# A change to a kernel

A Trainium2 kernel in raw Bass. Each change is traced through the code before it is run; then its result is given, and at the end why.

## The inputs

From the reference program:

~~~python
D_MODEL = 2048
BATCH = 1
SEQ = 256
DEPTH = 1
GRID_W = 64
CTX_LEN = 256
GLA_HEADS = 4
GLA_DK = 128
GLA_DV = 256
GLA_KEY_WIDTH = GLA_HEADS * GLA_DK
GLA_VAL_WIDTH = GLA_HEADS * GLA_DV
GATE_RANK = 16
GATE_TAU = 16.0
CHUNK = 64
FOURIER_GROUPS = 4
FOURIER_GROUP_DIM = 256
FOURIER_WIDTH = FOURIER_GROUPS * FOURIER_GROUP_DIM
N_BRANCHES = 2
D_FF = 4 * D_MODEL
N_MOD = 6
EPS = 1e-6
POS_TEMP = 10000.0
IN_SPLIT_WIDTHS = (GLA_KEY_WIDTH, GLA_KEY_WIDTH, GLA_VAL_WIDTH, GLA_VAL_WIDTH,
                   GATE_RANK, GATE_RANK, FOURIER_WIDTH, N_BRANCHES * D_MODEL)
IN_WIDTH = (2 * GLA_KEY_WIDTH + 2 * GLA_VAL_WIDTH + 2 * GATE_RANK
            + FOURIER_WIDTH + N_BRANCHES * D_MODEL)
HEAD_DIM = 128
D_MIX = D_MODEL
W_A = 6 * HEAD_DIM
W_B = 6 * HEAD_DIM
N_POOL_GROUPS = 4
POOL_WINDOWS = (2, 4, 8, 16)
G_C = HEAD_DIM
W_C = N_POOL_GROUPS * G_C
D_IN_TOT = 3 * W_A + 2 * W_B + W_C
K_SHORT = 3
K_CONFORMER = 31
K_FFN = 3
D_FF_2 = 5632
RMS_EPS = 1e-6
def setup_inputs(seed=0):
    out = dict(first_inputs(seed))
    for name, value in second_inputs(seed + 1).items():
        if name != "x":
            out[name + "_2"] = value
    return out
def setup_inputs(seed=0):
    import zlib
    import numpy as np
    out = dict(_drawn_inputs(seed))
    spreads = {}
    factors = {'ctx': 3.048,
     'c_ctx': 4.659,
     'norm1_g': 2.803,
     'b_lr_f': 7.175,
     'b_lr_b': 8.0,
     'gla_norm_g': 7.379,
     'conv_b_bias_2': 5.937,
     'ln_b_bias_2': 8.0,
     'conv_ffn_bias_2': 6.973,
     'norm2_g': 4.602}
    for name, (base, spread) in spreads.items():
        noise = np.random.default_rng([zlib.crc32(name.encode()), seed]).standard_normal(out[name].shape)
        drawn = base * np.exp(spread * noise) if base else spread * noise
        out[name] = __import__('jax').numpy.asarray(drawn.astype(out[name].dtype))
    for name, factor in factors.items():
        out[name] = (out[name] * factor).astype(out[name].dtype)
    return out
~~~

## The kernel

This version passes the check below. Parts that the changes do not touch are left out, as marked.

~~~python
import concourse.bass as bass
from concourse import mybir
from contextlib import ExitStack
P = 128
D = 2048
NT = 256
KT = D // P
GC = 512
NSLOT = 4
MODS = 6
HEADS, DK, DV = 4, 128, 256
KEYW, VALW, RANK = HEADS * DK, HEADS * DV, 16
# ... lines 13 to 42 left out
LRW = 64
# ... lines 44 to 64 left out
def build(nc, ins, out):
# ... lines 66 to 69 left out
    with ctx:
        def sb(name, shape, dt=f32):
            return ctx.enter_context(nc.sbuf_tensor(name, shape, dt))
        def sem(name):
            return ctx.enter_context(nc.semaphore(name))
        def overlay(hold, nbytes, *tensors):
            made = []
            for group in tensors:
                with ExitStack() as own:
                    made += [own.enter_context(nc.sbuf_tensor(n, s, d)) for n, s, d in group]
            sb(hold, [P, nbytes // 4])
            return made
# ... lines 82 to 95 stand in the diff
        con = sb("con", [P, NCON])
        ones = sb("ones", [P, P])
        rstd = sb("rstd", [P, 2, NT])
        root = sb("root", [P, NT])
        eps = sb("eps", [P, 2])
        posr = sb("posr", [P, 8, 4])
        mpre = sb("mpre", [P, 2, 2, KT])
        mods = sb("mods", [P, 4 * KT])
        a2 = sb("a2", [P, KT])
# ... lines 105 to 111 stand in the diff
            [("lab", [P, 2, KEYW], f32), ("keb", [P, 2, KEYW], f32), ("tq", [P, 2, KEYW], f32),
             ("state", [P, 2, HEADS, DV], f32), ("dft", [P, 2, 2 * NT], f32),
             ("smid", [P, HEADS, DV], f32)],
            [("mh", [P, KT, NT], f32r), ("ml", [P, KT, NT], f32r)],
            [("hf", [P, KT, NT], f32)])
        (xT, kiT, qdT, sT, wlr, lrT, dec, con2, yfh, yfl, xT2) = overlay(
            "region_x", 16384,
            [("xT", [P, KT, NT], f32)],
            [("kiT", [P, HEADS * P], f32), ("qdT", [P, HEADS * P], f32), ("sT", [P, 2, HEADS * P], f32),
             ("wlr", [LRW, KEYW], f32), ("lrT", [LRW, 2 * NT], f32),
# ... lines 122 to 128 stand in the diff
            [("qn", [P, 2, KEYW], f32), ("kn", [P, 2, KEYW], f32), ("vn", [P, 2, VALW], f32),
             ("un", [P, 2, 1024], f32), ("ckn", [P, 2, KEYW], f32), ("cvn", [P, 2, VALW], f32)],
            [("oh", [P, 8, NT], f32r), ("ol", [P, 8, NT], f32r), ("sg", [P, 8, NT], f32),
             ("osb", [P, 2, VALW], f32), ("pbuf", [P, 2, 2 * NT], f32)],
# ... lines 133 to 139 stand in the diff
        sqb = macc[:, :, :].rearrange("p g n -> p (g n)")
        g1b = pbuf[:, :, :].rearrange("p t n -> p (t n)")
        ident = con[:, 0:P]
        fix_w = con[:, P:P + 64].rearrange("p (g t) -> p g t", g=4)
        pair_w = con[:, P + 64:P + 66]
# ... lines 145 to 148 left out
        tiles = lambda ap: ap.rearrange("p (t n) -> p t n", n=NT)
        pcol = lambda name, i=0, n=1: par[:, COL[name] + i:COL[name] + i + n]
        raw_full = [sem(f"raw_full{s}") for s in range(NWIDE)]
        acc_free = [sem(f"acc_free{i}") for i in range(2)]
        names = """hi_n lo_n used mod_used cz_ok c_in par_in con_in x_in ctx_in csig_ok csl_ok cv_ok xt_sb xn_ok ma_ok mo_ok mod_acc macc_n sgm_ok gate_out gate_in0 gate_in1 sg_in
            sq_ok ms_ok rt_ok rs_ok tm_ok t2_ok hi_ok lo_ok mod_a mod_b eps_ok gla_in dft_in mrow_ok
            mT_ps nat_v a_self v_self
            lr_one z_ps ln_ok la_ok cum_ps kexp_ok qexp_ok ke_ok qk_ok qkT_ps qkT_sb sc_ps sc_sb u_ps
            st_ok sm_ok dec_ok o_ok oss_ok ort_ok ons_ok oT_ps ot_ok ohi_ok olo_ok p_ps p_sb y_ps yhi_ok ylo_ok
            x2_sq x2_add x2_ps x2_rt gg_ok u_hi u_lo x4_sq x4_add x4_ps x4_rt x4_s r1_ok x1_ok
# ... lines 159 to 165 stand in the diff
            for i in range(slot, slot + n):
                if PREV[st.k] is not None:
                    c = STREAM[PREV[st.k]]
                    before = STREAM[:PREV[st.k] + 1]
# ... lines 170 to 172 left out
                    elif c == "m":
                        sp.wait_ge(S["mod_acc"], n_mod - EARLY)
                    elif c == "f":
# ... lines 176 to 178 left out
                sp.dma_start(raw_slot(st.k)[:, 0:cols], ins[name][i]).then_inc(raw_full[RING[st.k]], 16)
# ... lines 180 to 188 left out
        def hi_piece(act, st):
            k, j = PIECE[st.p]
            r = st.p % 4
            if j == 0:
                slot_in(act, k)
            if st.p >= 4:
                act.wait_ge(S["used"], st.p - 3)
            nc.scalar.activation(whi[:, r, :], raw_slot(k)[:, 2 * GC * j:2 * GC * (j + 1)], ACT.Copy)\
                .then_inc(S["hi_n"], 1)
            st.p += 1
        def lo_piece(dve, st):
            k, j = PIECE[st.p]
            while EARLY <= st.m < EARLY + LATE and MSLOT[st.m] < k:
                mod_acc(dve, st)
            r = st.p % 4
            dve.wait_ge(S["hi_n"], st.p + 1)
            nc.vector.tensor_tensor(wlo[:, r, :], raw_slot(k)[:, 2 * GC * j:2 * GC * (j + 1)],
                                    whi[:, r, :].bitcast(f32), ALU.subtract).then_inc(S["lo_n"], 1)
            st.p += 1
        def conv_hi(act, st, n=8, met=None):
# ... lines 209 to 211 left out
        def conv_lo(dve, st, n=8, met=None, behind=None):
# ... lines 213 to 217 left out
        def group_done(eng, st):
            eng.wait_ge(S["used"], st.e)
        def feature_piece(pe, st, i, hi, lo, k0, nkt=KT, w=GC):
            r = st.p % 4
            pe.wait_ge(S["lo_n"], st.p + 1)
            for k in range(2 * GC // w):
                kt = k0 + k
                for t in range(w // P):
                    dst = acc[i][:, t * NT:(t + 1) * NT]
                    cols = slice(k * w + t * P, k * w + (t + 1) * P)
                    begin = kt == 0 and t % 2 == 0
                    nc.tensor.matmul(dst, whi[:, r, cols], hi[:, kt, :], start=begin, stop=False,
                                     skip_group_check=True)
                    nc.tensor.matmul(dst, whi[:, r, cols], lo[:, kt, :], start=False, stop=False,
                                     skip_group_check=True)
                    last = nc.tensor.matmul(dst, wlo[:, r, cols], hi[:, kt, :], start=False,
# ... lines 234 to 241 stand in the diff
            pe.wait_ge(S["lo_n"], st.p + 1)
            for k in range(2):
                kt, cols = k0 + k, slice(k * GC, (k + 1) * GC)
                for bank, off, hi, lo, t0 in outs:
                    dst = bank[:, off:off + GC]
# ... lines 247 to 253 stand in the diff
            if st.f[i]:
                pe.wait_ge(acc_free[i], st.f[i])
            st.f[i] += evictions
        def mm_feature(pe, st, i, hi, lo, frees, nkt=KT, w=GC, ready=None, free=None, each=None):
            if free:
                pe.wait_ge(*free)
                st.f[i] += frees
            else:
                acc_wait(pe, st, i, frees)
            for k0 in range(0, nkt, 2 * GC // w):
                if ready and k0 % 4 == 0:
                    ready(k0 // 4)
                if each:
                    each(k0)
                feature_piece(pe, st, i, hi, lo, k0, nkt, w)
        def plain_group(pe, st, i, h, frees, each, between):
            acc_wait(pe, st, i, frees)
# ... lines 271 to 282 left out
        def mm_lr(pe, st, i):
            acc_wait(pe, st, i, 1)
            r = st.p % 4
            pe.wait_ge(S["lo_n"], st.p + 1)
            for kt in range(KT):
                cols = slice(kt * LRW, (kt + 1) * LRW)
# ... lines 289 to 314 left out
        def mod_row(dve, n):
# ... lines 316 to 318 left out
            nc.vector.tensor_copy(mrow[:, :], mp[1][:, n % 2 * GC:(n % 2 + 1) * GC]).then_inc(S["mrow_ok"], 1)
        def mod_out(dve, n):
# ... lines 321 to 323 left out
            bias = par[:, COL["b_mod"] + 4 * g:COL["b_mod"] + 4 * g + 4].rearrange("p (a t) -> p a t", a=1)
            out = mpre[:, :, :, :].rearrange("p v a k -> p v (a k)")[:, :, 4 * g:4 * g + 4]
            nc.vector.tensor_tensor(out, col, bias.to_broadcast([P, 2, 4]), ALU.add).then_inc(S["mo_ok"], 1)
        def mod_acc(dve, st):
# ... lines 328 to 335 left out
            for t in range(4):
                kt, part = 4 * s + t, raw_slot(k)[:, t * GC:(t + 1) * GC]
                if kt == 0:
                    ins = nc.vector.tensor_scalar(macc[:, g % 2, :], part, csl[:, 0:1], None, ALU.mult)
                else:
                    ins = nc.vector.scalar_tensor_tensor(macc[:, g % 2, :], part, csl[:, kt:kt + 1],
                                                         macc[:, g % 2, :], ALU.mult, ALU.add)
                if t < 3:
                    ins.then_inc(S["macc_n"], 1)
                    dve.wait_ge(S["macc_n"], 3 * n + t + 1)
                else:
                    ins.then_inc(S["mod_acc"], 1)
# ... lines 348 to 357 left out
        def late_out(dve, st, bank, p):
            for i, g in enumerate(range(st.t, late_groups(p))):
                dve.wait_ge(S["mT_ps"], 8 + late_groups(p))
                col = bank[:, 16 + 8 * i:24 + 8 * i].rearrange("p (t v) -> p t v", v=2)[:, :, 0:1]
                bias = pcol("b_mod", 4 * (8 + g), 4).rearrange("p (t v) -> p t v", v=1)
                out = mods[:, 4 * g:4 * g + 4].rearrange("p (t v) -> p t v", v=1)
                nc.vector.tensor_tensor(out, col, bias, ALU.add).then_inc(S["mo_ok"], 1)
# ... lines 365 to 375 left out
        F_FFN = [f + 11 + 6 for f in F_OUT2]
        def all_read(eng, counts):
            for i in range(2):
                eng.wait_ge(acc_free[i], counts[i])
# ... lines 380 to 390 left out
        def norm_squares(act, k, src, ready=None):
            for q in range(4):
                n = 4 * k + q
                if n >= 2:
                    act.wait_ge(S["ms_ok"], n - 1)
                if ready:
                    act.wait_ge(S[ready], q + 1)
                nc.scalar.activation(tiles(tmp[:, q % 2, :]), src[:, 4 * q:4 * q + 4, :], ACT.Square)\
                    .then_inc(S["sq_ok"], 1)
        def norm_quad(pe, k, bank, q):
# ... lines 401 to 404 left out
            last.then_inc(S["ms_ok"], 1)
        def norm_sums(pe, k, bank):
            for q in range(4):
                norm_quad(pe, k, bank, q)
        def norm_root(act, k, bank, n=D, e=0):
            act.wait_ge(S["ms_ok"], 4 * k + 4)
            if k:
                act.wait_ge(S["rs_ok"], k)
            nc.scalar.activation(root[:, :], bank[:, 0:NT], ACT.Sqrt, bias=eps[:, e:e + 1],
                                 scale=1.0 / n).then_inc(S["rt_ok"], 1)
        def norm_rstd(dve, k):
            dve.wait_ge(S["rt_ok"], k + 1)
            nc.vector.reciprocal(rstd[:, k % 2, :], root[:, :]).then_inc(S["rs_ok"], 1)
        def rbc(k, n=4):
            return rstd[:, k % 2:k % 2 + 1, :].to_broadcast([P, n, NT])
# ... lines 420 to 438 left out
        def apply_act(act, n0, jobs):
            for i, (hi, src, scale, shift, a, cnt) in enumerate(jobs):
# ... lines 441 to 445 left out
                for t in range(cnt):
                    kt = a + t
                    part = tmp[:, n % 2, t * NT:(t + 1) * NT]
                    last = nc.scalar.activation(part, part if src is None else src[:, kt, :], ACT.Identity,
                                                bias=shift(kt) if shift else 0.0, scale=scale(kt))
# ... lines 451 to 459 left out
        def _(sp):
            st = Turn()
            sp.dma_start(par[:, 0:2 * KT], ins["par"][:, 0:2 * KT]).then_inc(S["c_in"], 16)
            sp.dma_start(posr[:, :, :].rearrange("p k t -> p (k t)"), ins["posr"]).then_inc(S["x_in"], 16)
            sp.dma_start(posc[:, :, :].rearrange("p k t -> p (k t)"), ins["posc"]).then_inc(S["x_in"], 16)
            sp.dma_start(xT[:, :, :].rearrange("p t n -> p (t n)"), ins["xT"]).then_inc(S["x_in"], 16)
            load_mod(sp, st, 4)
            sp.dma_start(ctxT[:, :, :].rearrange("p t n -> p (t n)"), ins["ctxT"]).then_inc(S["ctx_in"], 16)
# ... lines 468 to 502 left out
            for c in range(3):
                pairs = min(4, FT // 4 - 4 * c)
                for p in range(pairs):
                    if c + p == 0:
                        load(sp, st, "w_up_2", FT, 2)
                    load(sp, st, "w_up_2", 4 * (4 * c + p))
                    if c + p == 0:
                        load(sp, st, "w_up_2", FT + 2, 2)
                    else:
# ... lines 512 to 520 stand in the diff
            pool.wait_ge(S["lo_ok"], 7)
            pool.dma_start(wlr[:, :], ins["wlr"]).then_inc(S["gla_in"], 16)
            pool.dma_start(con2[:, :], ins["con2"]).then_inc(S["gla_in"], 16)
            pool.wait_ge(S["nat_v"], 4)
            pool.dma_start(dft[:, :, :], ins["dft"].rearrange("(t p) n -> p t n", p=P))\
                .then_inc(S["dft_in"], 16)
            for f in range(2, FILL):
                pool.wait_ge(acc_free[(f + 1) % 2], F_FILL[(f + 1) % 2] - (FILL - 1 - f) // 2)
                pool.dma_start(gates[f - 2], stage[:, :]).then_inc(S["gate_out"], 16)
            pool.wait_ge(S["gate_out"], 16 * (FILL - 2))
            pool.dma_start(stage[:, :], gates[2]).then_inc(S["gate_in0"], 16)
            pool.wait_ge(S["p_ps"], 4)
            for g in range(2):
                pool.dma_start(sg[:, 4 * g:4 * g + 4, :].rearrange("p t n -> p (t n)"), gates[g])\
# ... lines 535 to 537 left out
            for j in range(2):
                pool.wait_ge(acc_free[j % 2], F_FILL[j % 2] + (3 * j + 1) // 2 + 1)
                pool.dma_start((stage[:, :], g1b)[j], gates[4 + j]).then_inc(S[f"gate_in{j}"], 16)
            pool.wait_ge(acc_free[0], F_FILL[0] + 4)
            pool.dma_start(posc2[:, :, :].rearrange("p k t -> p (k t)"), ins["posc"]).then_inc(S["x_back"], 16)
# ... lines 543 to 548 stand in the diff
            act.dma_start(con[:, :], ins["con"]).then_inc(S["con_in"], 16)
            st = Turn()
            def own(n):
                act.wait_ge(S["a_self"], n)
            act.wait_ge(S["c_in"], 16)
            nc.scalar.activation(csig[:, :, :], pcol("c", 0, 2 * KT).rearrange("p (v k) -> p v k", v=2),
                                 ACT.Sigmoid).then_inc(S["csig_ok"], 1)
            act.wait_ge(S["eps_ok"], 3)
            norm_squares(act, 0, xT, "xt_sb")
            norm_root(act, 0, acc[0])
            act.wait_ge(S["ctx_in"], 16)
            norm_squares(act, 1, ctxT)
# ... lines 561 to 579 left out
            def evict_ctx(i, dst):
                act.wait_ge(S["used"], st.e)
                src = mp[1 - i][:, :].rearrange("p (t n) -> p t n", t=2)
                nc.scalar.activation(dst, src, ACT.Copy).then_inc(acc_free[i], 1)
# ... lines 584 to 594 left out
            nc.scalar.activation(dst[32:32 + RANK], src[32:32 + RANK], ACT.Copy).then_inc(acc_free[0], 1)
            ticks = [0]
            def tick(count):
                for _ in range(count):
# ... lines 599 to 601 left out
                    if j == 7 and f >= 2:
# ... lines 603 to 608 left out
                        else:
                            out.then_inc(acc_free[(f + 1) % 2], 1)
# ... lines 611 to 613 left out
            for m, (src, d, t) in enumerate(SCANS):
# ... lines 615 to 620 left out
                nc.scalar.activation(tq[:, 0, :], tq[:, 0, :], ACT.Exp, scale=-1.0).then_inc(S["a_self"], 1)
                own(a_n + 2)
                a_n += 2
                nc.scalar.activation(tq[:, 0, :], tq[:, 0, :], ACT.Ln, bias=1.0).then_inc(S["ln_ok"], 1)
# ... lines 625 to 631 left out
                if src:
# ... lines 633 to 638 left out
                    for h in range(HEADS):
                        last = nc.scalar.activation(smid[:, h, :], state[:, d, h, :], ACT.Copy,
                                                    scale=dec[:, h, 1:2])
                    last.then_inc(S["sm_ok"], 1)
                tick(T_CUM[m])
                if src:
                    act.wait_ge(S["qkT_ps"], l + 1)
                    nc.scalar.activation(kiT[:, :], mp[0][:, GC:2 * GC], ACT.Copy).then_inc(S["qkT_sb"], 1)
# ... lines 647 to 679 left out
            for j in range(4):
# ... lines 681 to 684 left out
                nc.scalar.activation(tmp[:, 1, :], acc[i][:, :], ACT.Sigmoid).then_inc(acc_free[i], 1)
# ... lines 686 to 689 left out
            for g in range(0, 4):
                C(st)
                i = 1 - g % 2
                act.wait_ge(acc_free[i], F_FILL[i] + 6 + g // 2 + 1)
# ... lines 694 to 704 left out
            def mix_quad(g):
                act.wait_ge(acc_free[g % 2], F_MLP[g % 2] - 1 + g // 2)
# ... lines 707 to 718 left out
            for c in range(0, MLP_CHUNKS):
                for g in range(4):
# ... lines 721 to 723 left out
                    nc.scalar.activation(tmp[:, 0, :], acc[g % 2][:, :], ACT.Relu).then_inc(S["relu_ok"], 1)
# ... lines 725 to 733 left out
            nc.scalar.activation(root[:, :], mp[0][:, 0:NT], ACT.Sqrt, bias=eps[:, 0:1], scale=1.0 / D)\
                .then_inc(S["x4_rt"], 1)
            act.wait_ge(S["x4_s"], 1)
            nc.scalar.activation(root[:, :], sx[:, :], ACT.Sqrt, bias=eps[:, 0:1], scale=1.0 / D)\
                .then_inc(S["x4_rt"], 1)
# ... lines 739 to 742 left out
            nc.scalar.activation(uT[:, 24:30, :], uT[:, 24:30, :], ACT.Sigmoid).then_inc(S["bsig_ok"], 1)
# ... lines 744 to 749 left out
            nc.scalar.activation(mh[:, 0:TA, :], uT[:, 12:12 + TA, :], ACT.Copy).then_inc(S["mxh_ok"], 1)
            act.wait_ge(S["pool_ps"], 1)
            for t in range(TC):
                last = nc.scalar.activation(uT[:, 30 + t, :], mp[0][:, t * NT:(t + 1) * NT], ACT.Copy,
                                            scale=pcol("pool_scale_2", t))
            last.then_inc(S["pool_sb"], 1)
            act.wait_ge(S["pool_sb"], 1)
            nc.scalar.activation(mh[:, TA + TB:KT, :], uT[:, 30:34, :], ACT.Copy).then_inc(S["mxh_ok"], 1)
# ... lines 758 to 764 left out
            for t in range(TB):
                last = nc.scalar.activation(uT[:, 24 + t, :], uT[:, 24 + t, :], ACT.Identity,
                                            bias=pcol("ln_b_bias_2", t), scale=pcol("ln_b_gain_2", t))
# ... lines 768 to 772 left out
            nc.scalar.activation(mh[:, TA:TA + TB, :], uT[:, 24:30, :], ACT.Copy).then_inc(S["mxh_ok"], 1)
            for n in range(4):
                C(st)
                i = 1 - n % 2
                if n < 3:
                    act.wait_ge(acc_free[i], F_U[i] + n // 2 + 1)
# ... lines 779 to 782 left out
                else:
                    group_done(act, st)
                    act.wait_ge(S["yq_ps"], 2)
                    for half in range(2):
                        cols = slice(half * GC, (half + 1) * GC)
                        nc.scalar.activation(tmp[:, 1, cols], acc[i][:, cols], ACT.Square).then_inc(S["y_sq"], 1)
# ... lines 789 to 791 left out
                    act.wait_ge(acc_free[i], F_U[i] + n // 2 + 1)
                if n:
                    act.wait_ge(S["yy_ok"], n)
                for t in range(4):
                    last = nc.scalar.activation(um2[:, t, :], yT[:, 4 * n + t, :], ACT.Square,
                                                scale=pcol("norm_mix_post_2", 4 * n + t))
                last.then_inc(S["gy_sq"], 1)
            for i, (a, n) in enumerate(N2_JOBS):
                act.wait_ge(S["xm_ok"], i + 1)
                for kt in range(a, a + n):
                    last = nc.scalar.activation(hf[:, kt, :], xT2[:, kt, :], ACT.Copy,
                                                scale=pcol("norm_ffn_pre_2", kt))
                last.then_inc(S["hf_ok"], 1)
                act.wait_ge(S["hf_ok"], i + 1)
                nc.scalar.activation(hh[:, a:a + n, :], hf[:, a:a + n, :], ACT.Copy).then_inc(S["fh_ok"], 1)
            act.wait_ge(S["zz_ok"], 1)
            nc.scalar.activation(root[:, :], tmp[:, 0, 0:NT], ACT.Sqrt, bias=eps[:, 0:1], scale=1.0 / D)\
# ... lines 809 to 816 stand in the diff
                        col = 16 * c + 4 * p + t + FT * v
                        last = nc.scalar.activation(
                            up[:, t, :], um[:, t, :], ACT.Identity,
# ... lines 820 to 825 stand in the diff
                            .then_inc(S["gs_ok"], 1)
                    else:
# ... lines 828 to 833 stand in the diff
                for g in range(4):
# ... lines 835 to 847 stand in the diff
            seen = [0]
            def own(ins):
                ins.then_inc(S["v_self"], 1)
                seen[0] += 1
                dve.wait_ge(S["v_self"], seen[0])
            dve.sem_inc(S["tap_ok"], 1)
            nc.vector.memset(ones[:, :], 1.0).then_inc(S["eps_ok"], 1)
            nc.vector.memset(eps[:, 0:1], EPS).then_inc(S["eps_ok"], 1)
            nc.vector.memset(eps[:, 1:2], LN_EPS).then_inc(S["eps_ok"], 1)
            dve.wait_ge(S["csig_ok"], 1)
            dve.wait_ge(S["cz_ok"], 1)
            nc.vector.tensor_tensor(cv[:, :, 0:2], pcol("c", 0, 2 * KT).rearrange("p (v k) -> p k v", v=2),
                                    csig[:, :, :].rearrange("p v k -> p k v"), ALU.mult).then_inc(S["cv_ok"], 1)
            nc.vector.tensor_tensor(csl[:, :], pcol("c", 0, KT), csig[:, 0, :], ALU.mult).then_inc(S["csl_ok"], 1)
# ... lines 862 to 872 left out
            def scaled(v, part):
                dve.wait_ge(S["rs_ok"], v + 1)
                for q in range(4):
                    x = part[:, 4 * q:4 * q + 4, :]
                    nc.vector.tensor_tensor(x, x, rbc(v), ALU.mult).then_inc(S["xn_ok"], 1)
# ... lines 878 to 915 left out
            def evict(i, dst):
                group_done(dve, st)
                src = acc[i][:, :].rearrange("p (t n) -> p t n", t=2)
                nc.vector.tensor_copy(dst, src).then_inc(acc_free[i], 1)
            group_done(dve, st)
            nc.vector.tensor_scalar(qn[:, :, :], acc[0][:, :].rearrange("p (t n) -> p t n", t=2),
                                    float(DK) ** -0.5, None, ALU.mult).then_inc(acc_free[0], 1)
# ... lines 923 to 934 left out
            def tick(count):
                for _ in range(count):
# ... lines 937 to 942 left out
                    elif j == 7 and f < 4:
                        dve.wait_ge(S["sgm_ok"], f - 1)
                        nc.vector.tensor_tensor(stage[:, :], acc[i][:, :], stage[:, :], ALU.mult)\
                            .then_inc(acc_free[i], 1)
            tick(T_FIRST)
            for m, (src, d, t) in enumerate(SCANS):
# ... lines 949 to 974 left out
                if src and d == 0:
                    nc.vector.tensor_copy(osb[:, t, :], mp[0][:, :]).then_inc(S["o_ok"], 1)
# ... lines 977 to 1133 left out
            for g in range(0, 2):
                for b in range(2):
                    if g + b:
                        C(4)
                        for kt in range(16 * (2 * g + b - 1) // 3, 16 * (2 * g + b) // 3):
                            nc.vector.scalar_tensor_tensor(xT2[:, kt, :], xT2[:, kt, :], pcol("final_norm_g", kt),
                                                           rstd[:, 0, :], ALU.mult, ALU.mult).then_inc(S["x1_ok"], 1)
# ... lines 1141 to 1144 left out
            def tap(i, sh):
# ... lines 1146 to 1148 left out
                if sh == KCONV:
                    dve.wait_ge(S["tap_ok"], done + KCONV + 1)
                    ins = nc.vector.tensor_tensor(tile(24), cacc[:, 0, :], cacc[:, 1, :], ALU.add)
                else:
# ... lines 1153 to 1155 left out
                    if sh == 0:
                        ins = nc.vector.tensor_scalar(part, x, w, par[:, ds(COL["conv_b_bias_2"] + i, 1)],
                                                      ALU.mult, ALU.add)
                    elif sh == 1:
                        nc.vector.memset(cacc[:, 1, 0:1], 0.0)
                        ins = nc.vector.tensor_scalar(part, x[:, 0:NT - 1], w, None, ALU.mult)
                    else:
                        ins = nc.vector.scalar_tensor_tensor(part, x[:, 0:NT - sh], w, part, ALU.mult, ALU.add)
                ins.then_inc(S["tap_ok"], 1)
            def taps(g, n0):
                piece = [0]
                def add():
# ... lines 1168 to 1252 left out
            for n in range(4):
# ... lines 1254 to 1258 left out
                nc.vector.tensor_copy(yT[:, 4 * n:4 * n + 4, :], tiles(acc[i][:, :])).then_inc(acc_free[i], 1)
                dve.wait_ge(acc_free[i], F_U[i] + n // 2 + 1)
# ... lines 1261 to 1271 left out
            for i, (a, n) in enumerate(N2_JOBS):
# ... lines 1273 to 1277 left out
                last.then_inc(S["xm_ok"], 1)
# ... lines 1279 to 1281 left out
            fold(yy, um2, False, "yy_ok")
            for i, (a, n) in enumerate(N2_JOBS):
                dve.wait_ge(S["fh_ok"], i + 1)
                nc.vector.tensor_tensor(hl[:, a:a + n, :], hf[:, a:a + n, :], hh[:, a:a + n, :].bitcast(f32),
                                        ALU.subtract).then_inc(S["fl_ok"], 1)
            dve.wait_ge(S["zz_ps"], 1)
            r, z = rstd[:, 0, :], tmp[:, 0, 0:NT]
            own(nc.vector.tensor_tensor(z, mp[1][:, GC:GC + NT], r, ALU.mult))
            own(nc.vector.scalar_tensor_tensor(z, mp[1][:, 0:NT], 2.0, z, ALU.mult, ALU.add))
            own(nc.vector.tensor_tensor(z, z, r, ALU.mult))
            nc.vector.tensor_tensor(z, z, sx[:, :], ALU.add).then_inc(S["zz_ok"], 1)
            dve.wait_ge(S["zz_rt"], 1)
# ... lines 1294 to 1307 stand in the diff
                        for t in range(4):
                            col = COL["conv_ffn_w_2"] + 2 * FT * (2 - sh) + 16 * c + 4 * p + t + FT * v
                            y = up[:, t, sh:NT]
                            last = nc.vector.scalar_tensor_tensor(
                                y, um[:, t, 0:NT - sh], par[:, ds(col, 1)], y,
                                ALU.mult, ALU.add)
                        if sh == 1:
# ... lines 1315 to 1320 stand in the diff
                            .then_inc(S["gu_ok"], 1)
                    else:
                        dve.wait_ge(S["gu_ok"], n + 1)
                        dve.wait_ge(S["cd_ok"], 2 * n + 2)
                        nc.vector.tensor_tensor(tiles(tmp[:, 1, :]), up1[:, :, :], up2[:, :, :], ALU.mult)\
                            .then_inc(S["gm_ok"], 1)
                        dve.wait_ge(S["fhi_ok"], n + 1)
# ... lines 1328 to 1339 stand in the diff
                    ffn_pair(st, c, p, 4 * c + p)
# ... lines 1341 to 1368 stand in the diff
            pe.wait_ge(S["cv_ok"], 1)
            pe.wait_ge(S["eps_ok"], 3)
            pe.wait_ge(S["con_in"], 16)
            for n in range(2):
                for s in range(4):
                    mod_slot(pe, st)
                    norm_quad(pe, n, (acc[0], mp[0])[n], s)
# ... lines 1376 to 1378 left out
            for i, evictions in ((0, 1), (1, 2)):
                acc_wait(pe, st, i, evictions)
# ... lines 1381 to 1406 left out
            for i in range(2):
                acc_wait(pe, st, i, 2)
                for k0 in range(0, KT, 2):
                    token_piece(pe, st, i, k0, mp[1 - i])
                    if i == 1 and k0 == 2:
                        pe.wait_ge(acc_free[0], st.f[0])
# ... lines 1413 to 1415 left out
            def tick(count):
                for _ in range(count):
# ... lines 1418 to 1420 left out
                    if j == 0:
                        acc_wait(pe, st, i, 1)
# ... lines 1423 to 1430 left out
            for i in range(2):
                pe.wait_ge(acc_free[i], evicted[i])
            stc = 0
            for m, (src, d, t) in enumerate(SCANS):
# ... lines 1435 to 1460 left out
                if src:
# ... lines 1462 to 1469 left out
                    for h in range(HEADS):
                        cols = slice(h * P, (h + 1) * P)
# ... lines 1472 to 1535 left out
            for j in range(4):
                for n, (hi, lo, nkt) in enumerate(((hh, hl, KT), (yfh, yfl, 8), (oh, ol, 8))):
                    if j == 0 and n == 2:
                        pe.wait_ge(S["olo_ok"], 2)
                    mm_feature(pe, st, (3 * j + n + 1) % 2, hi, lo, 1, nkt=nkt,
                               ready=None if j + n else o_turned)
# ... lines 1542 to 1552 left out
            def n2_ready(k0):
                pe.wait_ge(S["lo_ok"], 9 + (k0 // 2 if k0 < 4 else 1 + k0 // 4))
            for c in range(0, MLP_CHUNKS):
# ... lines 1556 to 1560 left out
                for g in range(4):
                    mm_feature(pe, st, g % 2, mh, ml, 1, free=(S["rsq_ok"], 4 * c + g + 3) if g < 2 else None,
                               ready=(lambda s: pe.wait_ge(S["hid_ok"], 4 * c + s + 1)) if g == 0 else None)
# ... lines 1564 to 1566 left out
            def u_ready(q):
                pe.wait_ge(S["u_lo"], q + 1)
                if q == 3:
                    pe.wait_ge(S["x4_add"], 6)
                    ones_sum(pe, mp[0][:, 0:NT], tmp[:, 0, :], True, True)
                    ones_sum(pe, mp[0][:, GC:GC + NT], stage[:, :], True, True).then_inc(S["x4_ps"], 1)
# ... lines 1573 to 1583 left out
            pe.wait_ge(S["x4_rt"], 2)
# ... lines 1585 to 1607 left out
            def hf_each(kt):
                for i, (a, n) in enumerate(N2_JOBS):
                    if kt == a:
                        pe.wait_ge(S["hf_ok"], i + 1)
            def zz_sums(s):
                if s == 3:
                    for k, total, sem in ((0, xy, "xy_ok"), (1, yy, "yy_ok")):
# ... lines 1615 to 1620 left out
            def split(s):
                pe.wait_ge(S["fl_ok"], 2 + s)
            def ffn(st, c, pairs, slots):
                for p in range(pairs):
                    for v in range(2):
# ... lines 1626 to 1648 stand in the diff
    same = (t[:, None] // HALF) == (t[None, :] // HALF)
    s, q = t[:, None], t[None, :]
    tau = np.float32(1 / 16)
    con = np.zeros((P, NCON), np.float32)
    con[:, P + 64:P + 66] = np.arange(P)[:, None] % 32 == np.arange(2)
    con[:, 0:P] = np.eye(P)
    con2 = np.zeros((P, 6 * P + 4), np.float32)
# ... lines 1656 to 1674 left out
    posc = lay(np.concatenate([np.sin(ec), np.cos(ec)], -1).astype(np.float32))
    return {"con": con, "con2": con2, "dft": dft, "posr": posr, "posc": posc}
def slots(w, width=GC):
# ... lines 1678 to 1680 left out
def kernel(**inputs):
# ... lines 1682 to 1685 left out
    arrays = dict(constants())
# ... lines 1687 to 1689 left out
    for name in ("w_mod", "w_fourier_out", "w_gla_out", "w_out", "w_mlp_in", "w_mlp_out", "w_out_2", "w_up_2",
                 "w_down_2"):
        arrays[name] = slots(w[name])
    win = w["w_in"]
    arrays["w_in"] = slots(np.concatenate([win[:, C_K:C_GOUT], win[:, C_Q:C_K], win[:, C_U:C_GFFT],
                                           win[:, C_GOUT:C_LR], win[:, C_GFFT:]], 1))
    lr = np.zeros((D, LRW), np.float32)
    lr[:, 0:RANK], lr[:, 32:32 + RANK] = win[:, C_LR:C_LR + RANK], win[:, C_LR + RANK:C_U]
    arrays["w_lr_in"] = lr.reshape(KT, P, LRW).transpose(1, 0, 2).reshape(1, P, KT * LRW)
    wlr = np.zeros((LRW, KEYW), np.float32)
    for d, part in enumerate("fb"):
        wlr[32 * d:32 * d + RANK] = w["w_lr_" + part]
        wlr[32 * d + RANK] = x["b_lr_" + part][0]
    arrays["wlr"] = wlr
    win2 = w["w_in_2"]
# ... lines 1705 to 1710 stand in the diff
    ins = {k: nc.dram_tensor(f"in_{k}", a.shape, mybir.dt.from_np(a.dtype), kind="ExternalInput").ap()
           for k, a in arrays.items()}
    out = nc.dram_tensor("out", (NT, D), mybir.dt.float32, kind="ExternalOutput").ap()
    build(nc, ins, out)
    r = run(nc, [{f"in_{k}": a for k, a in arrays.items()}], core_ids=[0])
    return r.results[0]["out"].reshape(1, NT, D)
~~~

## The check

Each version is built for the chip and then run in the instruction-level simulator with its race detector on. The run must end, and the outputs must be finite and agree with the reference within bounds. A version can fail by a data race, a semaphore race, a deadlock, NaN or inf, wrong values, a read of memory that it has not written, or a refusal by the build. The simulator fills memory that was never written with NaN and refuses most reads of bytes that still belong to an earlier tile. The race detector takes semaphore waits and drains, with what follows from them, as order. Queue order serves between TensorE's matmuls and transposes, except in the row-tile case below; on another engine it does not order a compute instruction's write after an earlier compute instruction's read, whatever the distance. It also counts as data races, when nothing orders them, two engines on one PSUM bank and 32-partition quadrant, reads included; two matmuls from different row tiles of one tiling mode into one bank and quadrant; and two Pool instructions in which different Q7 cores both read or both write the same 16 partitions, the cores being counted from each operand's start partition. A wait on an engine's compute instruction covers its earlier compute instructions. Most reads of SBUF or PSUM bytes last written under another tensor's name are refused, padding included.

## Change 1, to the kernel above

~~~diff
--- before.py
+++ after.py
@@ -82,14 +82,13 @@
         raw = sb("raw", [P, NSLOT, 4 * GC])
         whi = sb("whi", [P, 4, 2 * GC], f32r)
         wlo = sb("wlo", [P, 4, 2 * GC], f32r)
-        hh = sb("hh", [P, KT, NT], f32r)
-        hl = sb("hl", [P, KT, NT], f32r)
         tmp = sb("tmp", [P, 2, 4 * NT])
-        (mrow, cv, posc, macc, stage, _, posc2) = overlay(
+        (mrow, cv, posc, macc, stage, _, posc2, post) = overlay(
             "region_s", 8192,
             [("mrow", [P, GC], f32), ("cv", [P, KT, 32], f32), ("posc", [P, 8, 64], f32)],
             [("macc", [P, 2, GC], f32), ("stage", [P, 4 * NT], f32)],
-            [("hold_macc", [P, 2, GC], f32), ("posc2", [P, 8, 64], f32)])
+            [("hold_macc", [P, 2, GC], f32), ("posc2", [P, 8, 64], f32)],
+            [("post", [P, D], f32)])
         csl = sb("csl", [P, KT])
         pw = sb("pw", [P, TC, P])
         par = sb("par", [P, NPARAM])
@@ -105,7 +104,10 @@
         gg = sb("gg", [P, KT])
         fixed = sb("fixed", [P, 4, 16])
         oss = sb("oss", [P, 2, 2 * HEADS])
-        sx = sb("sx", [P, NT])
+        (hh, hl, xN, gN) = overlay(
+            "region_h", 32768,
+            [("hh", [P, KT, NT], f32r), ("hl", [P, KT, NT], f32r)],
+            [("xN", [P, 2, D], f32), ("gN", [P, 2, D], f32)])
         (ch, cl, lab, keb, tq, state, dft, smid, mh, ml, hf) = overlay(
             "region_a", 32768,
             [("ch", [P, KT, NT], f32r), ("cl", [P, KT, NT], f32r)],
@@ -122,7 +124,7 @@
              ("dec", [P, HEADS, 2], f32), ("con2", [P, 6 * P + 4], f32)],
             [("yfh", [P, 8, NT], f32r), ("yfl", [P, 8, NT], f32r)],
             [("xT2", [P, KT, NT], f32)])
-        (ctxT, csig, raw2, qn, kn, vn, un, ckn, cvn, oh, ol, sg, osb, pbuf, uT, cacc, yT, up1, up2, um1, um2, xy, yy, outn) = overlay(
+        (ctxT, csig, raw2, qn, kn, vn, un, ckn, cvn, oh, ol, sg, osb, pbuf, uT, cacc, yT, up1, up2, um1, um2, xy, yy, yN) = overlay(
             "region_b", 36864,
             [("ctxT", [P, KT, NT], f32),
              ("csig", [P, 2, KT], f32), ("raw2", [P, NWIDE - NSLOT, 4 * GC], f32)],
@@ -133,7 +135,9 @@
             [("uT", [P, UT, NT], f32), ("cacc", [P, 2, NT], f32)],
             [("yT", [P, KT, NT], f32), ("up1", [P, 4, NT], f32), ("up2", [P, 4, NT], f32),
              ("um1", [P, 4, NT], f32), ("um2", [P, 4, NT], f32), ("xy", [P, 2 * NT], f32), ("yy", [P, 2 * NT], f32)],
-            [("outn", [P, 2, D], f32)])
+            [("yN", [P, 2, D], f32)])
+        sx = sb("sx", [P, NT])
+        fss = sb("fss", [P, 3, 2, 4])
         gates = nc.dram_tensor("gates", [6, P, 4 * NT], f32, kind="Internal").ap()
         acc = [ctx.enter_context(nc.psum_tensor(f"acc{i}", [P, 4 * NT], f32)) for i in range(2)]
         mp = [ctx.enter_context(nc.psum_tensor(f"mp{i}", [P, 4 * NT], f32)) for i in range(2)]
@@ -159,7 +163,7 @@
             mt_ok mhi_ok mlo_ok x_back relu_ok rsq_ok hhi_ok hid_ok
             bsig_ok tap_ok a_ok mxh_ok mxl_ok pooled_ok pool_ps pool_sb pw_in ln_d ln_sq ln_ps ln_rt
             ln_z ln_sg vt_ok ct_ok cd_ok gs_ok gm_ok fhi_ok fid_ok gate_ok tap2_ok gu_ok f_used y_sq yq_ps y_rt gy_sq xy_ok yy_ok zz_ps zz_ok zz_rt
-            xm_ok hf_ok fh_ok fl_ok out_ps out_sb stored""".split()
+            xm_ok hf_ok fh_ok fl_ok post_in xt_ps xn_sb yf_sq gn_ok ss_ok ss_rt out_ok stored""".split()
         S = {n: sem(n) for n in names}
         block = ctx.enter_context(nc.Block())
         def load(sp, st, name, slot, n=4, cols=4 * GC):
@@ -234,8 +238,8 @@
                                             stop=kt == nkt - 1, skip_group_check=True)
             last.then_inc(S["used"], 1)
             st.p += 1
-        def token_piece(pe, st, i, k0, ctx_bank):
-            outs = [(acc[i], 0, hh, hl, 0), (acc[i], GC, hh, hl, P)]
+        def token_piece(pe, st, i, k0, ctx_bank, both=(hh, hl), nkt=KT):
+            outs = [(acc[i], 0, *both, 0), (acc[i], GC, *both, P)]
             if ctx_bank:
                 outs += [(ctx_bank, 0, ch, cl, 0), (ctx_bank, GC, ch, cl, P)]
             r = st.p % 4
@@ -247,7 +251,7 @@
                     nc.tensor.matmul(dst, hi[:, kt, t0:t0 + P], whi[:, r, cols], start=kt == 0, stop=False)
                     nc.tensor.matmul(dst, hi[:, kt, t0:t0 + P], wlo[:, r, cols], start=False, stop=False)
                     last = nc.tensor.matmul(dst, lo[:, kt, t0:t0 + P], whi[:, r, cols], start=False,
-                                            stop=kt == KT - 1)
+                                            stop=kt == nkt - 1)
             last.then_inc(S["used"], 1)
             st.p += 1
         def acc_wait(pe, st, i, evictions):
@@ -512,9 +516,12 @@
                         load(sp, st, "w_up_2", 4 * (FT // 4 + 4 * c + p))
                 for g in range(4):
                     load(sp, st, "w_down_2", 11 * g + 4 * c, pairs)
-            sp.wait_ge(S["out_sb"], 4)
-            sp.dma_start(out.rearrange("(t p) d -> p t d", p=P), outn[:, :, :]).then_inc(S["stored"], 16)
-            sp.wait_ge(S["stored"], 16)
+            for n in range(8):
+                t, g = n // 4, n % 4
+                sp.wait_ge(S["out_ok"], n + 1)
+                sp.dma_start(out[t * P:(t + 1) * P, g * GC:(g + 1) * GC], gN[:, t, g * GC:(g + 1) * GC])\
+                    .then_inc(S["stored"], 16)
+            sp.wait_ge(S["stored"], 128)
         @block.gpsimd
         def _(pool):
             nc.gpsimd.memset(cv[:, :, :], 0.0).then_inc(S["cz_ok"], 1)
@@ -543,6 +550,8 @@
             pool.wait_ge(acc_free[1], F_FILL[1] + 6)
             pool.dma_start(xT2[:, :, :].rearrange("p t n -> p (t n)"), ins["xT"]).then_inc(S["x_back"], 16)
             pool.dma_start(pw[:, :, :].rearrange("p g d -> p (g d)"), ins["pool_w_2"]).then_inc(S["pw_in"], 16)
+            pool.wait_ge(S["x4_rt"], 1)
+            pool.dma_start(post[:, :], ins["post"]).then_inc(S["post_in"], 16)
         @block.scalar
         def _(act):
             act.dma_start(par[:, 2 * KT:NPARAM], ins["par"][:, 2 * KT:NPARAM]).then_inc(S["par_in"], 16)
@@ -809,8 +818,13 @@
                 .then_inc(S["zz_rt"], 1)
             def ffn_pair(st, c, p, n):
                 for v in range(2):
+                    if n < v:
+                        C(st, 7, met=8)
+                    elif n:
+                        st.e += 8
                     if n + v:
-                        C(st)
+                        group_done(act, st)
+                        hi_piece(act, st)
                     act.wait_ge(acc_free[v], F_OUT2[v] + n + 2 * c + 1)
                     up, um = ((up1, um1), (up2, um2))[v]
                     for t in range(4):
@@ -820,6 +834,8 @@
                             bias=par[:, ds(COL["conv_ffn_bias_2"] + col, 1)],
                             scale=par[:, ds(COL["conv_ffn_w_2"] + 4 * FT + col, 1)])
                     last.then_inc(S["ct_ok"], 1)
+                    if n + v:
+                        hi_piece(act, st)
                     act.wait_ge(S["cd_ok"], 2 * n + v + 1)
                     if v == 0:
                         nc.scalar.activation(tiles(tmp[:, 0, :]), up1[:, :, :], ACT.Sigmoid)\
@@ -828,6 +844,8 @@
                         act.wait_ge(S["gm_ok"], n + 1)
                         nc.scalar.activation(mh[:, 4 * p:4 * p + 4, :], tiles(tmp[:, 1, :]), ACT.Copy)\
                             .then_inc(S["fhi_ok"], 1)
+                    if n + v:
+                        C(st, 6, met=0)
             for c in range(0, 2):
                 for p in range(4):
                     ffn_pair(st, c, p, 4 * c + p)
@@ -835,13 +853,26 @@
                     C(st)
             for p in range(3):
                 ffn_pair(st, 2, p, 8 + p)
+            def squares(g):
+                act.wait_ge(acc_free[g % 2], F_FFN[g % 2] - 1 + g // 2)
+                if g >= 2:
+                    act.wait_ge(S["yf_sq"], g - 1)
+                for t in range(2):
+                    last = nc.scalar.activation(tmp[:, g % 2, t * GC:(t + 1) * GC], yN[:, t, g * GC:(g + 1) * GC], ACT.Square,
+                                                accum_out=fss[:, 0, t, g:g + 1])
+                last.then_inc(S["yf_sq"], 1)
             for g in range(4):
                 C(st, 6)
-            all_read(act, F_FFN)
-            norm_squares(act, 2, yT)
-            act.wait_ge(S["ms_ok"], 12)
-            nc.scalar.activation(root[:, :], mp[0][:, 0:NT], ACT.Sqrt, bias=eps[:, 0:1], scale=1.0 / D)\
-                .then_inc(S["rt_ok"], 1)
+                if g:
+                    squares(g - 1)
+                act.wait_ge(S["xt_ps"], g + 1)
+                nc.scalar.activation(xN[:, :, g * GC:(g + 1) * GC],
+                                     mp[g % 2][:, :].rearrange("p (t n) -> p t n", t=2), ACT.Copy)\
+                    .then_inc(S["xn_sb"], 1)
+            squares(3)
+            act.wait_ge(S["ss_ok"], 1)
+            nc.scalar.activation(fss[:, 2, :, 0], fss[:, 1, :, 0], ACT.Sqrt, bias=eps[:, 0:1], scale=1.0 / D)\
+                .then_inc(S["ss_rt"], 1)
         @block.vector
         def _(dve):
             st = Turn()
@@ -1294,14 +1325,19 @@
             own(nc.vector.reciprocal(rstd[:, 1, :], root[:, :]))
             def ffn_pair(st, c, p, n):
                 for v in range(2):
+                    if n < v:
+                        C(7, met=8)
+                    elif n:
+                        st.e += 8
                     if n + v:
-                        C()
                         group_done(dve, st)
                     else:
                         dve.wait_ge(S["f_used"], 4)
                     up, um = ((up1, um1), (up2, um2))[v]
                     nc.vector.tensor_tensor(um[:, :, :], tiles(acc[v][:, :]), rbc(1), ALU.mult)\
                         .then_inc(acc_free[v], 1)
+                    if n + v:
+                        lo_piece(dve, st)
                     dve.wait_ge(acc_free[v], F_OUT2[v] + n + 2 * c + 1)
                     dve.wait_ge(S["ct_ok"], 2 * n + v + 1)
                     for sh in (1, 2):
@@ -1315,6 +1351,8 @@
                             last.then_inc(S["tap2_ok"], 1)
                             dve.wait_ge(S["tap2_ok"], 2 * n + v + 1)
                     last.then_inc(S["cd_ok"], 1)
+                    if n + v:
+                        lo_piece(dve, st)
                     if v == 0:
                         dve.wait_ge(S["gs_ok"], n + 1)
                         nc.vector.tensor_tensor(up1[:, :, :], up1[:, :, :], tiles(tmp[:, 0, :]), ALU.mult)\
@@ -1328,12 +1366,15 @@
                         nc.vector.tensor_tensor(ml[:, 4 * p:4 * p + 4, :], tiles(tmp[:, 1, :]),
                                                 mh[:, 4 * p:4 * p + 4, :].bitcast(f32), ALU.subtract)\
                             .then_inc(S["fid_ok"], 1)
-            def down_add(g, n):
-                y = yT[:, 4 * g:4 * g + 4, :]
-                if n < 4:
-                    ins = nc.vector.tensor_copy(y, tiles(acc[g % 2][:, :]))
+                    if n + v:
+                        C(6, met=0)
+            def down_add(c, g):
+                y = yN[:, :, g * GC:(g + 1) * GC]
+                src = acc[g % 2][:, :].rearrange("p (t n) -> p t n", t=2)
+                if c == 0:
+                    ins = nc.vector.tensor_copy(y, src)
                 else:
-                    ins = nc.vector.tensor_tensor(y, tiles(acc[g % 2][:, :]), y, ALU.add)
+                    ins = nc.vector.tensor_tensor(y, src, y, ALU.add)
                 ins.then_inc(acc_free[g % 2], 1)
             for c in range(0, 2):
                 for p in range(4):
@@ -1341,28 +1382,32 @@
                 for g in range(4):
                     C()
                     group_done(dve, st)
-                    down_add(g, 4 * c + g)
+                    down_add(c, g)
             for p in range(3):
                 ffn_pair(st, 2, p, 8 + p)
+            dve.wait_ge(S["post_in"], 16)
             for g in range(4):
                 C(6)
                 group_done(dve, st)
-                down_add(g, 8 + g)
-            all_read(dve, F_FFN)
-            dve.wait_ge(S["rt_ok"], 3)
-            own(nc.vector.reciprocal(rstd[:, 0, :], root[:, :]))
-            for q in range(4):
-                own(nc.vector.tensor_tensor(tiles(tmp[:, q % 2, :]), yT[:, 4 * q:4 * q + 4, :], rbc(0), ALU.mult))
-                for t in range(4):
-                    x = xT2[:, 4 * q + t, :]
-                    last = nc.vector.scalar_tensor_tensor(x, tmp[:, q % 2, t * NT:(t + 1) * NT],
-                                                          pcol("norm_ffn_post_2", 4 * q + t), x, ALU.mult, ALU.add)
-                last.then_inc(S["vt_ok"], 1)
-            for q in range(4):
-                dve.wait_ge(S["out_ps"], q + 1)
-                nc.vector.tensor_copy(outn[:, :, 4 * q * P:(4 * q + 4) * P],
-                                      mp[q % 2][:, :].rearrange("p (t n) -> p t n", t=2))\
-                    .then_inc(S["out_sb"], 1)
+                cols = slice(g * GC, (g + 1) * GC)
+                y = yN[:, :, cols]
+                nc.vector.tensor_tensor(y, acc[g % 2][:, :].rearrange("p (t n) -> p t n", t=2), y, ALU.add)\
+                    .then_inc(acc_free[g % 2], 1)
+                dve.wait_ge(acc_free[g % 2], F_FFN[g % 2] - 1 + g // 2)
+                nc.vector.tensor_tensor(gN[:, :, cols], y,
+                                        post[:, cols].rearrange("p (a n) -> p a n", a=1).to_broadcast([P, 2, GC]),
+                                        ALU.mult).then_inc(S["gn_ok"], 1)
+            dve.wait_ge(S["yf_sq"], 4)
+            nc.vector.tensor_reduce(fss[:, 1, :, 0], fss[:, 0, :, :], mybir.AxisListType.X, ALU.add)\
+                .then_inc(S["ss_ok"], 1)
+            dve.wait_ge(S["ss_rt"], 1)
+            own(nc.vector.reciprocal(fss[:, 1, :, 1], fss[:, 2, :, 0]))
+            dve.wait_ge(S["gn_ok"], 4)
+            dve.wait_ge(S["xn_sb"], 4)
+            for n in range(8):
+                t, cols = n // 4, slice(n % 4 * GC, (n % 4 + 1) * GC)
+                nc.vector.scalar_tensor_tensor(gN[:, t, cols], gN[:, t, cols], fss[:, 1, t, 1:2], xN[:, t, cols],
+                                               ALU.mult, ALU.add).then_inc(S["out_ok"], 1)
         @block.tensor
         def _(pe):
             st = Turn()
@@ -1626,23 +1671,24 @@
                         if c + p + v:
                             mm_feature(pe, st, v, hh, hl, 1, ready=split if c + p == 0 else None)
                 for g in range(4):
-                    mm_feature(pe, st, g % 2, mh, ml, 1, nkt=4 * slots,
-                               ready=(lambda s: pe.wait_ge(S["fid_ok"], 4 * c + s + 1)) if g == 0 else None)
-            for c in range(0, 2):
-                ffn(st, c, 4, 4)
-            ffn(st, 2, 3, 3)
-            norm_sums(pe, 2, mp[0])
-            for q in range(4):
-                pe.wait_ge(S["vt_ok"], q + 1)
+                    acc_wait(pe, st, g % 2, 1)
+                    for k0 in range(0, 4 * slots, 2):
+                        if g == 0 and k0 % 4 == 0:
+                            pe.wait_ge(S["fid_ok"], 4 * c + k0 // 4 + 1)
+                        token_piece(pe, st, g % 2, k0, None, (mh, ml), 4 * slots)
+                        if c == 2 and k0 == 4:
+                            x_turn(g)
+            def x_turn(q):
                 if q >= 2:
-                    pe.wait_ge(S["out_sb"], q - 1)
-                elif q == 0:
-                    pe.wait_ge(S["rt_ok"], 3)
+                    pe.wait_ge(S["xn_sb"], q - 1)
                 for t in range(2):
                     for f in range(4):
                         last = nc.tensor.transpose(mp[q % 2][:, t * GC + f * P:t * GC + (f + 1) * P],
                                                    xT2[:, 4 * q + f, t * P:(t + 1) * P], ident)
-                last.then_inc(S["out_ps"], 1)
+                last.then_inc(S["xt_ps"], 1)
+            for c in range(0, 2):
+                ffn(st, c, 4, 4)
+            ffn(st, 2, 3, 3)
 def constants():
     import numpy as np
     t = np.arange(P)
@@ -1705,6 +1751,7 @@
     arrays["w_in_2"] = np.concatenate([slots(win2[:, C2_B:]), slots(win2[:, 0:4 * GC]),
                                        slots(win2[:, 4 * GC:C2_B], NT)])
     arrays["pool_w_2"] = x["pool_w_2"].reshape(TC, P, P).transpose(1, 0, 2).reshape(P, TC * P)
+    arrays["post"] = np.broadcast_to(x["norm_ffn_post_2"].reshape(1, D), (P, D))
     arrays["par"] = np.concatenate([x[name].reshape(n, P) for name, n in PROWS]).T
     arrays = {k: np.ascontiguousarray(a) for k, a in arrays.items()}
     nc = bacc.Bacc("TRN2", target_bir_lowering=False, num_devices=1)
~~~

### Trace

1. Hunks in order.
 - hh and hl move into `region_h` with xN and gN; post joins `region_s`; yN replaces outn; sx moves; fss is added.
 - Semaphores: out_ps and out_sb go; post_in, xt_ps, xn_sb, yf_sq, gn_ok, ss_ok, ss_rt and out_ok come.
 - `token_piece` gains `both` and `nkt`.
 - The store becomes eight DMAs from gN, and Pool loads post.
 - `ffn_pair` on ACT and DVE spreads its conversions.
 - The down projection becomes token-major, into yN.
 - The last norm uses accumulated squares.
 - PE turns xT2 through mp during the last chunk.
 - The host adds `arrays["post"]`.

2. Space. xN and gN are 2*2048*4 = 16384 bytes each, 32768 together, the old size of hh plus hl. post is 2048*4 = 8192, exactly `region_s`. yN is 16384 of 36864. Only fss grows the total, by 96 bytes. yN lies on yT's 16384 bytes and stops before up1, so up1, up2, um1 and um2 survive its writes.

3. Does yN overwrite a live yT? Its first write is `tensor_copy(y, src)` at c = 0, g = 0. ACT's yT squares end in gy_sq. The chain to the FFN (xm_ok, hf_ok, fh_ok, zz_ok) follows the update of xT2. By c = 0 DVE has passed four ct_ok waits on ACT, which cover ACT's earlier reads. Each yN element is first written by the copy, then added to. Between chunks DVE waits `acc_free[v], F_OUT2[v] + n + 2 * c + 1`, which covers its own previous yN writes.

4. xN and gN over hh and hl. ACT writes xN after `xt_ps`, which PE raises inside the c = 2 down groups, after every up matmul in PE order. DVE writes gN after `group_done` on a down group, so hh and hl have no reader left. ACT reads neither any more, and DVE's last hl write is its own and was consumed through fl_ok.

5. post over mrow, cv, posc, macc, stage and posc2. Pool waits `x4_rt` >= 1. PE's last printed stage read is `ones_sum(pe, mp[0][:, GC:GC + NT], stage[:, :], ...)`, which raises x4_ps, and the ACT root that raises x4_rt reads that round's mp[0]. No later printed line reads stage, macc or sqb. The wait just before that root is left out, and so are any later uses in the convolution part. DVE reads post after `post_in` 16, the full count of one DMA.

6. `token_piece`, last chunk: nkt = 12, k0 = 0..10, six pieces. kt runs 0..11 and stop falls at 11. Outputs are acc[i] columns 0..511 and 512..1023, one bank each, with a start at kt = 0 in each. The stationary operand is mh[:, kt, t0:t0+128]; the moving one is 512 columns of whi. That gives tokens by features, matching the [P, 2, GC] view. Per acc there are 11 up evictions and 6 down ones, so F_FFN still holds.

7. Do the conversion counts close? First trip n = 0, v = 1: `C(st, 7, met=8)`, then `group_done` on eight pieces. An up group has 16/2 = 8 pieces. Seven suffice only if one piece is already converted. The load order puts `w_up_2`, FT, 2 slots ahead of the plain v = 0 slots, which points to some lead, but the lines that set it and the body of `conv_hi` are left out. With a lead of one, 7 finishes the group, and the later 1 + 1 + 6 = 8 convert the next group. Each later trip adds 8 to st.e and converts 8.

8. Does that lead fit at the end? The ffn calls convert 7 + 21*8 = 175 pieces against 168 before. The final calls therefore run past the last piece unless the conversion stops at the end of PIECE. The three hidden lines of `conv_hi` would hold such a bound, and a standing lead in the passing code would need it too. The printed lines do not decide this.

9. Ring test with lead one. Let B be the start of the last chunk's down pieces. After the last pair pieces up to B+7 are converted; the highest needed used >= B+4, inside group 0, whose fid_ok is raised by DVE before its own `C(6, met=0)`. Down g = 0 converts B+8..B+13, needing used B+10, inside group 1 on acc[1], already free. Then DVE evicts group 0. At g = 1 pieces up to B+19 need used B+16, inside group 2, which needs acc[0], freed just before; x_turn(2) comes after B+15 is used and needs xn_sb 1, raised by ACT at g = 0. At g = 2 group 3 needs acc[1], freed at g = 1, and x_turn(3) needs xn_sb 2. No cycle. With a lead of four, g = 0 would need used B+13, a group-2 piece waiting for an eviction behind that conversion: a deadlock. The size of the hidden lead matters.

10. mp banks. x_turn(0) and x_turn(1) have no explicit wait. mp[1] was last read by DVE for z, and PE has since taken fid_ok from DVE; fid_ok follows fhi_ok from ACT, which covers ACT's mp reads. q = 2, 3 wait xn_sb 1, 2. PE writes one mp while ACT reads the other. xT2 is final through xm_ok, then hf_ok, which `hf_each` waits.

11. squares. g = 0 waits acc_free[0] >= F_FFN[0]-1, the group-0 eviction; g = 3 waits F_FFN[1]. tmp's readers on DVE come earlier than those evictions. g = 2 waits yf_sq 1 before rewriting tmp[:, 0]. accum_out writes fss[:, 0, t, g], all eight cells before `yf_sq` 4. The reduce takes [P, 2, 4] to [P, 2]; ss_ok, ss_rt and `own` order the reduce, root and reciprocal.

12. Output. gn_ok 4 and xn_sb 4 precede the eight updates; each raises out_ok, and SP stores piece n after n+1. Eight DMAs give 128, waited once, so no partial count is trusted. The value is x + y*post*rstd, per token on partitions.

13. Weighing. Data order, banks and bytes close on printed lines. The riskiest new access is gN over hl, closed by `group_done`. The remaining doubt is the unseen conversion lead and end bound: a lead of one reads naturally with 7 and met=8, while a different lead would stall. The forecast is a pass, with deadlock as the alternative.

Verdict before the run: it passes the check (chance of passing: 66 in 100).

### Result

The version deadlocked.

~~~text
DeadlockException: Deadlock detected!
simulate(): machine quiescent with 20 timeline(s) still parked — deadlock:
  core 0 I-1058: parked on SemWait { wait: SyncWait { sync_type: semaphore, id: 248, ant_name: Some("out_ok"), wait_mode: sem_ge_imm, wait_value: Some(1), wait_reg: None }, receive_overhead_ns: 0 }
  core 0 I-27367: parked on SemWait { wait: SyncWait { sync_type: semaphore, id: 106, ant_name: Some("acc_free0"), wait_mode: sem_ge_imm, wait_value: Some(47), wait_reg: None }, receive_overhead_ns: 12 }
  core 0 I-27556: parked on SemWait { wait: SyncWait { sync_type: semaphore, id: 96, ant_name: Some("barrier_Pool_Activation_PE_DVE_SP_gather"), wait_mode: sem_ge_imm, wait_value: Some(4), wait_reg: None }, receive_overhead_ns: 8 }
  core 0 I-3842: parked on SemWait { wait: SyncWait { sync_type: semaphore, id: 110, ant_name: Some("used"), wait_mode: sem_ge_imm, wait_value: Some(794), wait_reg: None }, receive_overhead_ns: 8 }
  core 0 I-7645: parked on SemWait { wait: SyncWait { sync_type: semaphore, id: 108, ant_name: Some("hi_n"), wait_mode: sem_ge_imm, wait_value: Some(798), wait_reg: None }, receive_overhead_ns: 7 }
[cut]
~~~

## Trying a fix

Step 9's lead of four. With B = 781, ACT's `used` 794 is B+13 and DVE's `hi_n` 798 is piece B+16; PE's `acc_free0` 47 is likely group 2's wait for group 0's eviction. Five conversions at g = 0 stop at B+15, whose B+12 is reachable.

~~~diff
--- before.py
+++ after.py
@@ -863,5 +863,5 @@
                 last.then_inc(S["yf_sq"], 1)
             for g in range(4):
-                C(st, 6)
+                C(st, 6 if g else 5, met=6)
                 if g:
                     squares(g - 1)
@@ -1388,5 +1388,5 @@
             dve.wait_ge(S["post_in"], 16)
             for g in range(4):
-                C(6)
+                C(6 if g else 5, met=6)
                 group_done(dve, st)
                 cols = slice(g * GC, (g + 1) * GC)
~~~

At g = 0 piece B+15 needs `used` B+12, both first groups. At g = 1 piece B+21 needs B+18, all of group 2, whose accumulator and `xn_sb` 1 are then ready. The last two pieces convert at g = 2. `met=6` keeps `group_done` aligned, assuming `met` replaces the default count. The build already tolerated requests past the final piece. A race between `post` and left-out users of its region remains possible. Chance of passing: 77 in 100.

The patched version passed the check.

The run confirms that five conversions at g = 0, on ACT and DVE, end the stall; the patched version was not run on a chip. It cures the cycle and adds no wait. It gives up one early conversion there, piece B+16 moving behind group 0's eviction. That `met=6` keeps the default count was a guess at left-out lines. B = 781 was read off the printed 794 with the lead of four.

## Why change 1 failed

The rule is the code's own ring wait, `st.p - 3`: a conversion may stand before an eviction only if the pieces whose use it awaits can run without that eviction. Here PE cannot pass B+12 until group 0 is evicted. With L the lead before `C(st, 7, met=8)`, the last pair leaves L+7 down pieces converted, and six more at g = 0 need `used` B+L+9.

The surplus comes from `ffn_pair`, which after n = 10, v = 1 still converts 1 + 1 + 6 = 8 pieces although a down group of the last chunk has 12/2 = 6. In the earlier kernel `C` ran for its own group before that group's eviction, so 8 and 6 each matched, and the lead did not grow.

A chip running these waits would hang too.

The trace in hindsight. Step 9 had the right cycle and threshold, but ran its test with a lead of one, which step 13 says "reads naturally with 7 and met=8". Its "pieces up to B+7", its "needing used B+10" and its "No cycle" are therefore false here: the pieces reach B+10, and g = 0 needs `used` B+13.

Step 7 quoted the evidence without counting it: `load(sp, st, "w_up_2", FT, 2)` puts two slots of the v = 1 group ahead of the plain v = 0 slots, and `hi_piece` cuts each slot into pieces of `2 * GC` from `4 * GC`. Two slots are four pieces, just what `whi`'s four places hold.

Step 13 named the open lead as the remaining doubt and still forecast a pass. Its "a different lead would stall" does not follow from this cycle: at g = 0 a lead of two needs `used` B+11 and a lead of three B+12, neither behind group 0's eviction. Step 8's end bound did not cause the stall; the patched version still asks for conversions past the last piece and passes. Step 3's "four ct_ok waits" is a miscount without effect: four pairs with two values of v each make eight.

To carry over. When conversions through a ring are moved ahead by one group, set each look-ahead count against the size of the group it feeds, especially where sizes change. Then test the furthest ring wait against the eviction queued behind it, with the lead counted from the load order.
